# A change to a kernel

A Trainium2 kernel in Tile. Each change is traced through the code before it is run; then its result is given, and at the end why.

## The inputs

From the reference program:

~~~python
D_MODEL = 1024
BATCH = 1
SEQ = 256
DEPTH = 2
DEC_BATCH = 1
DEC_SEQ = 1024
PAST_LEN = 256
GRID_W = 64
N_EVEN = (DEPTH + 1) // 2
N_ODD = DEPTH // 2
EPS = 1e-6
ROPE_BASE = 10000.0
NEG_INF = -1e30
Q_BLOCK = 128
A_HEADS = 16
A_KV_HEADS = 4
A_HEAD_DIM = 64
A_WIDTH = A_HEADS * A_HEAD_DIM
A_KV_WIDTH = A_KV_HEADS * A_HEAD_DIM
WINDOW = 128
BLOCK = 128
B_HEADS = 4
B_HEAD_DIM = 256
B_WIDTH = B_HEADS * B_HEAD_DIM
B_CHUNK = 64
B_CONV = 3
C_HEADS = 16
C_NOPE = 64
C_ROPE = 32
C_VDIM = 64
C_Q_RANK = 384
C_KV_RANK = 256
C_WIDTH = C_HEADS * C_VDIM
AB_SIZES = [A_WIDTH, A_KV_WIDTH, A_KV_WIDTH, A_WIDTH, B_WIDTH, B_WIDTH, B_WIDTH, B_WIDTH, B_WIDTH, 4 * B_HEADS]
AB_IN = sum(AB_SIZES)
AB_SPLITS = [sum(AB_SIZES[:i + 1]) for i in range(len(AB_SIZES) - 1)]
C_SIZES = [C_Q_RANK, C_KV_RANK, C_ROPE, C_WIDTH]
C_IN = sum(C_SIZES)
C_SPLITS = [sum(C_SIZES[:i + 1]) for i in range(len(C_SIZES) - 1)]
kernel_name = "hybrid_dit_swa_mlstm_mla_step"
F32 = jnp.float32
~~~

The reference program's inputs, by name, type and shape:

~~~text
x_prompt: float32 [1, 256, 1024]
x_sample: float32 [1, 1024, 1024]
cache_a_k: float32 [1, 1, 256, 4, 64]
cache_a_v: float32 [1, 1, 256, 4, 64]
state_b_mem: float32 [1, 1, 2, 4, 256, 256]
state_b_norm: float32 [1, 1, 2, 4, 256]
state_b_max: float32 [1, 1, 2, 4]
cache_c_kv: float32 [1, 1, 256, 256]
cache_c_krope: float32 [1, 1, 256, 32]
c: float32 [1, 1024]
c_ctx: float32 [1024]
norm_g: float32 [2, 1024]
w_mod: float32 [2, 1024, 3072]
b_mod: float32 [2, 3072]
w_in_ab: float32 [1, 1024, 7696]
sink_a: float32 [1, 16]
conv_b: float32 [1, 3, 2048]
gate_bias_b: float32 [1, 16]
norm_b: float32 [1, 1024]
w_out_ab: float32 [1, 2048, 1024]
w_in_c: float32 [1, 1024, 1696]
q_norm_c: float32 [1, 384]
w_qb_c: float32 [1, 384, 1536]
kv_norm_c: float32 [1, 256]
w_kvb_c: float32 [1, 256, 2048]
w_out_c: float32 [1, 1024, 1024]
final_norm: float32 [1024]
~~~

## The kernel

This version passes the check below. Parts that the changes do not touch are left out, as marked.

~~~python
import itertools
from contextlib import ExitStack
from functools import partial
import numpy as np
import concourse.bass as bass
import concourse.tile as tile
from concourse import mybir
F32 = mybir.dt.float32
F32R = mybir.dt.float32r
BF16 = mybir.dt.bfloat16
AF = mybir.ActivationFunctionType
ALU = mybir.AluOpType
# ... lines 13 to 15 left out
D = 1024
# ... lines 17 to 20 left out
NT = T // 128
KD = D // 128
# ... lines 23 to 27 left out
def _rope_tables(n_tok, width, grid_w=64, base=10000.0):
    half = width // 4
# ... lines 30 to 33 left out
    cos = np.zeros((width, n_tok), f32)
    sin = np.zeros((width, n_tok), f32)
# ... lines 36 to 43 left out
    reps = 128 // width
# ... lines 45 to 65 left out
class Kern:
    def __init__(self, tc, I, O, dbg):
        self.tc, self.nc, self.I, self.O, self.dbg = tc, tc.nc, I, O, dbg
        self.uid = 0
    def nm(self, s):
        self.uid += 1
        return f"{s}_{self.uid}"
    def mm(self, out, lhsT, rhs, start, stop):
        return self.nc.tensor.matmul(out, lhsT, rhs, start=start, stop=stop)
# ... lines 75 to 77 left out
    def t(self, pool, shape, dt, tag, bufs=None):
        return pool.tile(shape, dt, tag=tag, name=self.nm(tag), **({"bufs": bufs} if bufs else {}))
    def set_psum(self, **banks):
        for p in getattr(self, "psum", {}).values():
            p.release()
        self.psum = {k: self.tc.alloc_tile_pool(name=self.nm("ps" + k), bufs=n, space=PSUM, reuse_waits="tile")
                     for k, n in banks.items()}
# ... lines 85 to 96 left out
    def dma(self, out, in_):
        f = lambda a: a.bitcast(F32) if a.dtype == F32R else a
        self.nc.sync.dma_start(f(out), f(in_))
    def dma_act(self, out, in_):
        self.nc.scalar.dma_start(out, in_)
def body(tc, I, O, dbg=None, stop_at=None):
    K = Kern(tc, I, O, dbg)
    with ExitStack() as ctx:
        K.const = ctx.enter_context(tc.tile_pool(name="const", bufs=1))
        K.dram = ctx.enter_context(tc.tile_pool(name="dram", bufs=1, space=DRAM))
        K.left = lambda n: tc.alloc_tile_pool(name=n, bufs=1, side="left", reuse_waits="tile")
        K.right = lambda n: tc.alloc_tile_pool(name=n, bufs=1, side="right", reuse_waits="tile")
        K.set_psum(S=6, T=2)
# ... lines 110 to 113 left out
def pipelined(gens, ahead):
    waiting = []
    for g in gens:
        for use in g:
            waiting.append(use)
            if len(waiting) > ahead:
                waiting.pop(0)()
            yield
    for use in waiting:
        use()
def setup_consts(K):
    nc, c = K.nc, K.const
    small = c.tile([128, 6, 128], F32, tag="small", name="small")
    K.dma(small, K.I["k_small"].rearrange("p (a f) -> p a f", a=6))
    K.small = small
    K.ident = small[:, 0, :]
    K.mbf = c.tile([128, 3, 128], BF16, tag="mbf", name="mbf")
    nc.vector.tensor_copy(K.mbf[:, 0, :], small[:, 0, :])
    nc.vector.tensor_copy(K.mbf[:, 1:3, :], small[:, 4:6, :])
    unit = c.tile([128, 5], F32, tag="unit", name="unit")
    nc.vector.memset(unit, 0.0)
    nc.vector.memset(unit[:, 1:2], 1.0)
    K.vpad = unit[:, 1:5].rearrange("p (a e) -> p a e", a=2)
    K.sel = [unit[:, 1:3], unit[:, 0:2]]
    K.mhalf = c.tile([128, 1], F32, tag="mhalf", name="mhalf")
    nc.vector.memset(K.mhalf, -0.5)
def setup_cond(K, sp):
    nc, c = K.nc, K.const
    K.condT = c.tile([128, 16], F32, tag="condT", name="condT")
    crow = sp.tile([16, 128], F32, tag="crow", name="crow")
    cth = sp.tile([16, 128], F32, tag="cth", name="cth")
    K.dma(crow[0:8, :], K.I["c"].rearrange("a (k p) -> (a k) p", p=128))
    K.dma(crow[8:16, :], K.I["c_ctx"].rearrange("(k p) -> k p", p=128))
    nc.scalar.activation(cth, crow, AF.Tanh, scale=0.5)
    nc.vector.scalar_tensor_tensor(crow, cth, 1.0, crow, ALU.add, ALU.mult)
    ps = K.ps()
    K.tr(ps[:, 0:16], crow)
    nc.vector.tensor_copy(K.condT, ps[:, 0:16])
    grow = sp.tile([16, 128], F32, tag="grow", name="grow")
    K.dma(grow, K.I["norm_g"].rearrange("l (k p) -> (l k) p", p=128))
    K.gcol = c.tile([128, 16], F32, tag="gcol", name="gcol")
    ps = K.ps()
    K.tr(ps[:, 0:16], grow)
    nc.vector.tensor_copy(K.gcol, ps[:, 0:16])
    brow = sp.tile([16, 128], F32, tag="brow", name="brow")
    K.dma(brow, K.I["b_mod"][0, 0:2 * D].rearrange("(k p) -> k p", p=128))
    K.bcol = sp.tile([128, 16], F32, tag="bcol", name="bcol")
    ps = K.ps()
    K.tr(ps[:, 0:16], brow)
    nc.vector.tensor_copy(K.bcol[:, 0:8], ps[:, 0:8])
    nc.vector.tensor_scalar(K.bcol[:, 8:16], ps[:, 8:16], 1.0, None, ALU.add)
    K.modd = [K.t(K.dram, [2, 3 * D], F32, f"modd{l}") for l in range(2)]
    K.A = [None, None]
    K.Bm = [None, None]
def mod_load(K, pool, k):
    ws = []
    for i in range(2):
        w = K.t(pool, [128, KD, 128], F32, "wm", 4)
        f = slice(i * D + k * 128, i * D + (k + 1) * 128)
        K.dma(w, K.I["w_mod"][0, :, f].rearrange("(k p) f -> p k f", p=128))
        ws.append(w)
    return ws
def mod_start(K, pool, k, ws):
    nc, l, c = K.nc, 0, K.const
    if k == 0:
        K.A[l], K.Bm[l] = [c.tile([128, 2, 8], F32, tag=f"{n}{l}", name=f"{n}{l}") for n in "AB"]
    ps = K.ps()
    for i in range(2):
        for j in range(KD):
            K.mm(ps[0:2, i * 128:(i + 1) * 128], K.condT[:, j:16:8], ws[i][:, j, :], j == 0, j == KD - 1)
    rows = K.t(pool, [2, 256], F32, "mrow", 3)
    nc.scalar.mul(rows, ps[0:2, 0:256], 0.5)
    def columns():
        pc = K.ps()
        for i in range(2):
            K.tr(pc[:, 2 * i:2 * i + 2], rows[:, i * 128:(i + 1) * 128])
        nc.vector.tensor_scalar(K.Bm[l][:, :, k], pc[:, 0:2], K.bcol[:, k:k + 1], None, ALU.add)
        nc.vector.tensor_scalar(K.A[l][:, :, k], pc[:, 2:4], K.bcol[:, 8 + k:9 + k], K.gcol[:, k:k + 1],
                                ALU.add, ALU.mult)
    return columns
def mod_ab(K, l, mv):
    nc, c = K.nc, K.const
    A = c.tile([128, 2, 8], F32, tag=f"A{l}", name=f"A{l}")
    B = c.tile([128, 2, 8], F32, tag=f"B{l}", name=f"B{l}")
    for cd in range(2):
        nc.vector.tensor_copy(B[:, cd, :], mv[:, cd, 0, :])
# ... lines 200 to 243 stand in the diff
    def load(self):
        if self.w is None:
            self.w = load_w(self.K, self.wp, self.K.I[self.src][0], self.cols, *self.size)
    def run(self):
        yield from self.fn(self.w)
def weave(main, n, side, total, lag=0):
    spent = 0
    for i in range(n):
        next(main, None)
        while spent * n < (i + 1 - lag) * total:
            spent += next(side, total)
    for _ in side:
        pass
class Dense:
    def __init__(self, blocks):
        self.blocks, self.mods, self.t = blocks, iter(()), -8
    def run(self, *args):
        for _ in self.stream(*args):
            pass
    def stream(self, n, step=0):
        for _ in range(n):
            b = self.blocks.pop(0)
            b.load()
            if self.blocks:
                self.blocks[0].load()
            for cost in b.run():
                self.t += cost if step else 0
                while step and self.t >= step:
                    next(self.mods, None)
                    self.t -= step
                yield cost
def mod_cols(K, l, sp):
    nc = K.nc
    rows = K.t(sp, [32, 128], F32, "modrow", 1)
    for a in range(2):
        K.dma(rows[a * 16:(a + 1) * 16, :], K.modd[l][a, 0:2 * D].rearrange("(k p) -> k p", p=128))
    ps = K.psT()
    K.tr(ps[:, 0:32], rows)
    mc = K.t(sp, [128, 32], F32, "modc", 1)
    nc.vector.tensor_copy(mc, ps[:, 0:32])
    mod_ab(K, l, mc.rearrange("p (c a k) -> p c a k", c=2, a=2))
def gate_rows(K, p, l):
    return [gate_row(K, p, l, cd, f"gate{cd}") for cd in range(2)]
def gate_row(K, p, l, cd, tag="gate"):
    t = K.t(p, [128, D], F32, tag, 1)
    K.dma(t, K.modd[l][cd:cd + 1, 2 * D:3 * D].to_broadcast([128, D]))
    return t
def rstd_of(K, pool, ss, n, eps, tag):
    nc = K.nc
    w = ss.shape[1]
    r = K.t(pool, [128, w], F32, tag, 4)
    nc.vector.tensor_scalar(r, ss, 1.0 / n, eps, ALU.mult, ALU.add)
    nc.gpsimd.tensor_tensor(r, r, K.mhalf.to_broadcast([128, w]), ALU.pow)
    return r
def hT_chunk(K, l, ci, xs_tiles, tmp_pool):
    nc = K.nc
    tok0, N = CHUNKS[ci]
    cd = 0 if ci < 2 else 1
    A, B = K.A[l], K.Bm[l]
    for k in range(KD):
        ps = K.psT()
        for i, xs in enumerate(xs_tiles):
            K.tr(ps[:, i * 128:(i + 1) * 128], xs[:, k * 128:(k + 1) * 128])
        t = K.t(tmp_pool, [128, 512], F32, "hT_t", 2)
        nc.vector.tensor_scalar(t[:, 0:N], ps[:, 0:N], A[:, cd, k:k + 1], B[:, cd, k:k + 1], ALU.mult, ALU.add)
        hh = K.hTh[ci][:, k, :]
        hl = K.hTl[ci][:, k, :]
        nc.scalar.copy(hh, t[:, 0:N])
        (nc.gpsimd if k % 3 == 2 else nc.vector).tensor_sub(hl, t[:, 0:N], hh.bitcast(F32))
def xT_tile(K, x, xT):
    for a in range(0, KD, 4):
        ps = K.psT()
        for k in range(4):
            K.tr(ps[:, k * 128:(k + 1) * 128], x[:, (a + k) * 128:(a + k + 1) * 128])
        dst, src = xT[:, a:a + 4, :], ps.rearrange("p (k t) -> p k t", k=4)
        if a:
            K.nc.vector.tensor_copy(dst, src)
        else:
            K.nc.scalar.copy(dst, src)
def xT_mod(K, l, ci, k, t):
    nc = K.nc
    cd = 0 if ci < 2 else 1
    hh, hl = K.hTh[ci][:, k, :], K.hTl[ci][:, k, :]
    nc.vector.tensor_scalar(t, t, K.A[l][:, cd, k:k + 1], K.Bm[l][:, cd, k:k + 1], ALU.mult, ALU.add)
    nc.scalar.copy(hh, t)
    (nc.gpsimd if (k + ci) % 2 else nc.vector).tensor_sub(hl, t, hh.bitcast(F32))
def norm_x(K, pool, x, bufs=5):
    nc = K.nc
    xs = K.t(pool, [128, D], F32, "xs", bufs)
    ss = K.t(pool, [128, 1], F32, "xss", 4)
    nc.scalar.activation(xs, x, AF.Square, accum_out=ss)
    r = rstd_of(K, pool, ss, D, EPS, "xr")
# ... lines 336 to 343 left out
def load_w(K, wp, src, cols, bufs=8, width=256, kt=2):
    nc = K.nc
    F = sum(n for _, n in cols)
    out = []
    for a in range(0, KD, kt):
        wf = K.t(wp, [128, kt, width], F32, "wf", 2)[:, :, 0:F]
        wh = K.t(wp, [128, kt, width], F32R, "wh", bufs)[:, :, 0:F]
        wl = K.t(wp, [128, kt, width], F32R, "wl", bufs)[:, :, 0:F]
# ... lines 352 to 359 left out
def proj_T(K, w, fs, ci, M=128):
    N = CHUNKS[ci][1]
    ps = K.ps()
    out = ps[0:M, 0:N]
    for k in range(KD):
# ... lines 365 to 369 left out
        K.mm(out, b, h, False, k == KD - 1)
    return ps
def proj_N(K, w, fs, F, tt):
    ci, i = chunk_of(tt)
    s = slice(i * 128, (i + 1) * 128)
    ps = K.ps()
    out = ps[:, 0:F]
    for k in range(KD):
        wh, wl = w[k]
        h, l = K.hTh[ci][:, k, s], K.hTl[ci][:, k, s]
        a, b = wh[:, fs:fs + F], wl[:, fs:fs + F]
        K.mm(out, h, a, k == 0, False)
        K.mm(out, h, b, False, False)
        K.mm(out, l, a, False, k == KD - 1)
    return ps
ROT16 = [(i + 16) % 32 for i in range(32)]
ROT8 = [(i // 16) * 16 + (i % 16 + 8) % 16 for i in range(32)]
def rope(K, pool, ps, P, tok0, N, tab, rot, eng=None):
    nc = K.nc
    t = K.t(pool, [128, 512], F32, "rp_t", 2)
    s = K.t(pool, [128, 512], F32, "rp_s", 2)
    nc.vector.tensor_mul(t[0:P, 0:N], ps[0:P, 0:N], tab[0:P, 0, tok0:tok0 + N])
    nc.vector.stream_shuffle(s[0:P, 0:N], ps[0:P, 0:N], rot)
    nc.gpsimd.tensor_mul(s[0:P, 0:N], s[0:P, 0:N], tab[0:P, 1, tok0:tok0 + N])
    (eng or nc.vector).tensor_add(t[0:P, 0:N], t[0:P, 0:N], s[0:P, 0:N])
    return t
def split_out(K, pool, src, P, N, scale, dh, dl, eng=None):
    nc = K.nc
    src = src[0:P, 0:N]
    h = K.t(pool, [128, 512], F32R, "so_h", 2)[0:P, 0:N]
    l = K.t(pool, [128, 512], F32R, "so_l", 2)[0:P, 0:N]
    if scale is None:
        nc.scalar.copy(h, src)
        (eng or nc.vector).tensor_sub(l, src, h.bitcast(F32))
    else:
        nc.scalar.mul(h, src, scale)
        nc.vector.scalar_tensor_tensor(l, src, scale, h.bitcast(F32), ALU.mult, ALU.subtract)
    K.dma(dh, h)
    K.dma(dl, l)
def vsplit_out(K, pool, src, ng, dst):
    nc = K.nc
    t = K.t(pool, [128, 512], F32R, "so_h", 2)[:, 0:ng * 128].rearrange("p (g a d) -> p g a d", g=ng, a=2)
    s = src.rearrange("p (g d) -> p g d", g=ng)
    nc.scalar.copy(t[:, :, 0, :], s)
    nc.vector.tensor_sub(t[:, :, 1, :], s, t[:, :, 0, :].bitcast(F32))
    K.dma(dst, t)
def silu2_out(K, pool, ps, N, dst, tag="sz_th"):
    nc = K.nc
    th = K.t(pool, [128, 512], F32, tag, 2)[:, 0:N]
    nc.scalar.activation(th, ps[:, 0:N], AF.Tanh, scale=0.5)
    nc.vector.scalar_tensor_tensor(th, th, 1.0, ps[:, 0:N], ALU.add, ALU.mult)
    K.dma(dst, th if len(dst.shape) == 2 else th.rearrange("p (c t) -> p c t", t=128))
def layer_ab(K):
    nc, I = K.nc, K.I
    left, right = K.left, K.right
    d = K.d = {}
    dram = lambda shape, dt, n: K.t(K.dram, shape, dt, n)
    d["vhl"] = dram([12, 128, 4, 128], F32R, "vhl")
    d["kh"], d["kl"] = [[dram([128, 1536], F32R, f"k{s}{j}") for j in range(2)] for s in "hl"]
    d["qh"], d["ql"] = [[dram([256, T], F32R, f"q{s}{g}") for g in range(4)] for s in "hl"]
    d["sza"] = [dram([256, T], F32, f"sza{g}") for g in range(4)]
    d["aT"] = [dram([KD, 128, 128], F32, f"aT{t}") for t in range(NT)]
    d["bT"] = [dram([KD, 128, 128], F32, f"bT{t}") for t in range(NT)]
    d["in"] = [dram([NT, 128, 1028], F32, f"in{h}") for h in range(4)]
    d["st"] = [dram([NT, 128, 1024], F32, f"st{h}") for h in range(4)]
    d["sd"] = [dram([NT, 128, 256], F32R, f"sd{h}") for h in range(4)]
    d["g"] = dram([4, NT, 2, 3, 128], F32, "grow")
    K.hTh, K.hTl = [], []
    hp = right("hT0")
    for ci, (t0, N) in enumerate(CHUNKS):
        K.hTh.append(hp.tile([128, KD, N], F32R, tag=f"hh{ci}", name=f"hTh{ci}"))
        K.hTl.append(hp.tile([128, KD, N], F32R, tag=f"hl{ci}", name=f"hTl{ci}"))
    wp = K.wp = right("w0")
    sp = left("start")
    setup_cond(K, sp)
    def load_x(tt):
        x = K.t(sp, [128, D], F32, "xin", 6)
        K.dma(x, x_src(K, tt))
        ss = K.t(sp, [128, 1], F32, "xss", 4)
        jk = K.t(sp, [128, D], BF16, "xjk", 1)
        nc.scalar.activation(jk, x, AF.Square, accum_out=ss)
        r = rstd_of(K, sp, ss, D, EPS, "xr")
# ... lines 452 to 458 stand in the diff
    done, ready, late = [], [], []
    def start_x(tt):
        x = load_x(tt)
        ci, i = chunk_of(tt)
        def rest():
            xT_tile(K, x, xT[ci][:, :, i * 128:(i + 1) * 128])
            if i == CHUNKS[ci][1] // 128 - 1:
                ready.append(ci)
                for j in done:
                    xT_mod(K, 0, ci, j, xT[ci][:, j, :])
        return rest
    def start_mod(k):
        ws = mod_load(K, sp, k)
        fin = mod_start(K, sp, k, ws)
        def rest():
            fin()
            done.append(k)
            for ci in ready:
                xT_mod(K, 0, ci, k, xT[ci][:, k, :])
        return rest
    xs, ks = iter(range(NT)), iter(range(KD))
    for n, a in enumerate("mxmxmxmxmxmxmxmxxx"):
        late.append(start_x(next(xs)) if a == "x" else start_mod(next(ks)))
        if n == 12:
            blocks[0].load()
        if len(late) > 2:
            late.pop(0)()
    for f in late:
        f()
    sp.release()
    gp = left("gates")
    tp = right("bproj")
# ... lines 491 to 517 stand in the diff
    K.dma(rtab, I["k_ropea"].rearrange("p (a t) -> p a t", a=2))
    blocks.append(DenseBlock(K, wp, [(O_KA, 256)], partial(a_keys, K), 6, 272))
    for g in range(4):
        blocks += a_proj(K, wp, g)
    weave(ml[3].first(), 10, dense.stream(2), 60)
    weave(ml[3].second(), 10, dense.stream(2), 2*30)
    bp.release()
    K.set_psum(D=2, mm=1, V=1, T=2)
    ap = left("att")
    a_sinks(K, ap)
    attn = pipelined([a_attn(K, ap, g) for g in range(4)], 2)
    banks = itertools.cycle((partial(K.bank, "mm"), K.psT, K.psT))
    def beside(n):
        K.ps = lambda: next(banks)()
        for i, cost in enumerate(dense.stream(5)):
            if i == n:
                del K.ps
            yield cost
    weave(attn, 21, beside(6), 150, 0)
    tp.release()
    wp.release()
    hp.release()
    p = right("wo1")
    w = I["w_out_ab"][0]
    ks = [8, 9, 10, 11, 12, 13, 14, 15, 0, 1, 2, 3]
    wt = load_wout(K, p, w, ks)
    K.y1 = [K.t(K.dram, [128, D], F32, f"y1_{t}") for t in range(NT)]
    K.y2 = [K.t(K.dram, [128, D], F32, f"y2_{t}") for t in range(NT)]
    gate = gate_rows(K, p, 0)
    def first_part(tts):
        for tt in tts:
            srcs = [(d["bT"][tt], 0, 6), (d["bT"][tt], 6, 8, d["aT"][tt], 0, 4)]
            K.dma(K.y1[tt], out_tile(K, p, srcs, wt, gate[0 if tt < 8 else 1], x_src(K, tt), 6))
            yield 1
    weave(attn, 4 * NT + 1 - 21, first_part(range(9)), 9, 7)
    K.ps = lambda: next(banks)()
    for _ in first_part(range(9, NT)):
        pass
    p.release()
    ap.release()
    gp.release()
    del K.ps
    K.set_psum(S=5, T=3)
    p = left("wo2")
    wt = load_wout(K, p, w, range(4, 8))
    hp = K.hp1 = right("hT1")
    K.hTh, K.hTl = [], []
    for ci, (t0, N) in enumerate(CHUNKS):
        K.hTh.append(hp.tile([128, KD, N], F32R, tag=f"hh{ci}", name=f"h1Th{ci}"))
        K.hTl.append(hp.tile([128, KD, N], F32R, tag=f"hl{ci}", name=f"h1Tl{ci}"))
    wp = K.w1 = right("w1")
    sp = right("cst")
    K.cblocks = c_blocks(K)
    K.cblocks[0].load()
    xst = []
    for tt in range(NT):
        if tt in (0, 8):
            gate = gate_row(K, p, 0, tt // 8)
        y = out_tile(K, p, [(d["aT"][tt], 4, 8)], wt, gate, K.y1[tt], 4, xb=2)
        K.dma(K.y2[tt], y)
        xst.append(norm_x(K, sp, y, 4))
        ci, i = chunk_of(tt)
        if i == CHUNKS[ci][1] // 128 - 1:
            hT_chunk(K, 1, ci, xst, sp)
            xst = []
    sp.release()
    p.release()
def load_wout(K, p, src, ks):
    nc = K.nc
    stage = [K.t(p, [128, D], F32, "o_y", 2) for _ in range(2)]
    out = [[p.tile([128, D], F32R, tag=f"{t}{i}", name=K.nm(t)) for t in ("woh", "wol")] for i in range(len(ks))]
    for i, (k, (wh, wl)) in enumerate(zip(ks, out)):
        wf = stage.pop(0) if stage else K.t(p, [128, D], F32, "o_y", 2)
        K.dma(wf, src[k * 128:(k + 1) * 128, :])
        nc.scalar.copy(wh, wf)
        (nc.gpsimd if i % 3 else nc.vector).tensor_sub(wl, wf, wh.bitcast(F32))
    return out
def out_tile(K, p, srcs, wt, gate, res, nk, each=None, xb=1, fast=False):
    nc = K.nc
    x = K.t(p, [128, D], F32, "o_x", xb)
    K.dma(x, res)
    y = K.t(p, [128, D], F32, "o_y", 2)
    parts = []
    for src in srcs:
# ... lines 602 to 612 left out
        parts += [(ah[:, k, :], al[:, k, :]) for k in range(n)]
    last = len(parts) - 1
    for n in range(2):
        sl = slice(n * 512, (n + 1) * 512)
        ps = K.ps()
        for i, ((ah, al), (wh, wl)) in enumerate(zip(parts, wt)):
# ... lines 619 to 627 left out
    nc, I, d, tp = K.nc, K.I, K.d, K.tp
    for tt in range(NT):
        ps = proj_N(K, wt, 0, 272, tt)
# ... lines 631 to 643 left out
    nc, I, d, tp, rtab = K.nc, K.I, K.d, K.tp, K.rtab
# ... lines 645 to 668 left out
def a_sinks(K, ap):
    nc = K.nc
    K.sink = ap.tile([128, 16], F32, tag="sink", name="sink")
    K.dma(K.sink, K.I["sink_a"].to_broadcast([128, 16]))
# ... lines 673 to 689 left out
def a_attn(K, ap, g):
# ... lines 691 to 701 left out
    for b in range(NT):
# ... lines 703 to 719 left out
        for pr in range(2):
# ... lines 721 to 724 left out
            for hi in range(2):
                h = 4 * g + 2 * pr + hi
                S = K.t(K.psum["D"], [128, 1024], F32, "D")
# ... lines 728 to 746 left out
def a_use(K, ap, PP, VA, kbs, off, sz, g, b):
    nc, d = K.nc, K.d
    av = K.psV()
    for i, kb in enumerate(kbs):
# ... lines 751 to 763 left out
    nc.vector.scalar_tensor_tensor(o[0:64], avv[0:64, :, 0, :], 0.5, o[0:64], ALU.mult, ALU.add)
    nc.vector.scalar_tensor_tensor(o[64:128], avv[64:128, :, 1, :], 0.5, o[64:128], ALU.mult, ALU.add)
    nc.gpsimd.tensor_mul(sz, o, sz)
    K.dma(d["aT"][b][2 * g:2 * g + 2].rearrange("j p t -> p j t"), sz)
def gates(K, pp, gp, gt):
    nc, I = K.nc, K.I
    cw = gp.tile([48, 128], F32, tag="cwr", name="cwr")
    K.dma(cw, I["conv_b"][0].rearrange("j (k p) -> (j k) p", p=128))
    K.cw = pp.tile([128, 3, 16], F32, tag="cw", name="cw")
    ps = K.psT()
# ... lines 774 to 779 left out
    K.nb = pp.tile([128, 8], F32, tag="nb", name="nb")
    ps = K.psT()
# ... lines 782 to 784 left out
    K.dma(gb, I["gate_bias_b"].to_broadcast([128, 16]))
    nc.vector.tensor_add(gt, gt, gb.unsqueeze(1).to_broadcast([128, NT, 16]))
# ... lines 787 to 800 left out
    nc.vector.tensor_scalar(z, e, 2.0, None, ALU.add)
# ... lines 802 to 805 left out
    nc.vector.tensor_scalar(s, z2, co[8], co[7], ALU.mult, ALU.add)
    for i in range(6, -1, -1):
        nc.vector.tensor_mul(s, s, z2)
        nc.vector.tensor_scalar(s, s, co[i], None, ALU.add)
# ... lines 810 to 836 left out
    nc.vector.tensor_tensor_scan(B[f, :], rst[f, :], LF[f, :], 0.0, ALU.mult, ALU.add)
    nc.vector.tensor_tensor_scan(B[b, ::-1], rst[b, ::-1], LF[b, ::-1], 0.0, ALU.mult, ALU.add)
    for lo, hi, ini in ((0, TS, True), (TS, T, False)):
        for rows, rev in ((f, False), (b, True)):
# ... lines 841 to 843 left out
            nc.vector.tensor_tensor_scan(v[0], v[1], v[2], m0[rows, :] if ini else 0.0, ALU.add, ALU.max)
# ... lines 845 to 847 left out
    mp = gp.tile([36, NT], F32, tag="mp", name="mp")
    mn = gp.tile([36, NT], F32, tag="mn", name="mn")
    bl = gp.tile([36, NT], F32, tag="bl", name="bl")
    for X in (mp, mn, bl):
# ... lines 852 to 858 left out
    nc.vector.tensor_copy(mp[f, 1:8], mn[f, 0:7])
    nc.vector.tensor_copy(mp[f, 0:1], m0[f, :])
    nc.vector.tensor_copy(mp[f, 9:10], mn[f, 8:9])
    nc.vector.tensor_copy(mp[b, 0:7], mn[b, 1:8])
    nc.vector.tensor_copy(mp[b, 7:8], m0[b, :])
    nc.vector.tensor_copy(mp[b, 8:9], mn[b, 9:10])
# ... lines 865 to 868 left out
    bc = lambda X: X.unsqueeze(2).to_broadcast([36, NT, 128])
    r3 = lambda X: X.rearrange("p (c t) -> p c t", t=128)
    nc.vector.tensor_add(r3(wi), r3(u), bc(mp))
# ... lines 872 to 876 left out
    nc.vector.tensor_add(dl, dl, mp)
# ... lines 878 to 887 left out
    K.w0 = pp.tile([128, 2, 4, NT], F32, tag="w0b", name="w0b")
    for a in range(2):
        K.dma(K.w0[:, a], d["w0"][32 * a:32 * a + 4, :].rearrange("h c -> (h c)").unsqueeze(0)
                          .to_broadcast([128, 4 * NT]).rearrange("p (h c) -> p h c", h=4))
    yield
    K.cols = []
    for nm, src in (("cv", v), ("cws", ws), ("cem", M)):
        col = pp.tile([128, NT, 36], F32, tag=nm, name=nm)
        ps = K.psT()
# ... lines 897 to 900 left out
def b_proj(K, wp, tp, h):
    nc, d = K.nc, K.d
    def qk_block(qk, wt):
        for j in range(2):
# ... lines 905 to 915 left out
            for t0, n, o in ((0, TS, 1), (TS, TP, TS + 3)):
                xv = x[:, t0:t0 + n]
                nc.gpsimd.tensor_scalar(xv, pre[:, o:o + n], cw[:, 1:2], 1.0, ALU.mult, ALU.mult)
                nc.vector.scalar_tensor_tensor(xv, pre[:, o - 1:o - 1 + n], cw[:, 0:1], xv, ALU.mult, ALU.add)
                nc.vector.scalar_tensor_tensor(xv, pre[:, o + 1:o + 1 + n], cw[:, 2:3], xv, ALU.mult, ALU.add)
            nc.scalar.activation(th, x, AF.Tanh, scale=1.0 if qk == 0 else 16.0)
            nc.vector.scalar_tensor_tensor(x, th, 1.0, x, ALU.add, ALU.mult)
# ... lines 923 to 949 left out
def mlstm(K, bp, h):
    nc, I, d = K.nc, K.I, K.d
# ... lines 952 to 960 left out
    def prep(c, dr, kT, qT, um, km, sd):
# ... lines 962 to 972 left out
        nc.vector.tensor_mul(um, S[:, 0:128].unsqueeze(1).to_broadcast([128, 2, 128]), um)
        nc.scalar.copy(sd[:, :, 0, :], um)
        nc.vector.tensor_sub(sd[:, :, 1, :], um, sd[:, :, 0, :].bitcast(F32))
    def step(c, dr, sample, first, last, other, turn=False):
# ... lines 977 to 984 left out
        K.dma(g[:, i:], d["g"][h, c, dr, i:].unsqueeze(0).to_broadcast([128, 3 - i, 128]))
# ... lines 986 to 1010 left out
        zero = first and not sample
        K.mm(out, sl, vh, False, zero)
        key = (dr, sample)
        if first:
            st[key] = new_state(dr, sample)
        C = st[key]
        if not zero:
            qw = K.t(bp, [128, 2, 128], F32, "qw", 2)
            nc.gpsimd.tensor_mul(qw, qT, g[:, 2, :].unsqueeze(1).to_broadcast([128, 2, 128]))
# ... lines 1020 to 1031 left out
        if not (sample and last):
# ... lines 1033 to 1037 left out
            dC = [K.psS() for _ in range(2)]
# ... lines 1039 to 1043 left out
            for j in range(2):
                if zero:
                    nc.vector.tensor_copy(C[:, j, :], dC[j][:, 0:258])
                else:
                    nc.vector.scalar_tensor_tensor(C[:, j, :], C[:, j, :], K.w0[:, dr, h, c:c + 1], dC[j][:, 0:258],
                                                   ALU.mult, ALU.add)
# ... lines 1050 to 1060 left out
        nc.vector.scalar_tensor_tensor(hh, out[:, 0:256], r[:, 0:1], sf[:, 256:512], ALU.mult, ALU.add)
        nc.vector.scalar_tensor_tensor(hh, tho, 1.0, hh, ALU.add, ALU.mult)
# ... lines 1063 to 1073 left out
    def first():
        for i in range(4):
            step(i, 0, True, i == 0, False, True, i == 3)
            yield
            step(7 - i, 1, True, i == 0, False, True, i == 3)
            if i == 1:
                yield
                step(8, 0, False, True, False, True)
                yield
                step(9, 1, False, True, False, True)
            yield
    def second():
        for i in range(4, 8):
            step(i, 0, True, False, i == 7, False, i == 4)
            yield
            step(7 - i, 1, True, False, i == 7, False, i == 4)
            if i == 5:
                yield
                step(9, 0, False, False, True, False)
                yield
                step(8, 1, False, False, True, False)
                for dr in range(2):
                    C = st[(dr, False)]
                    K.dma(K.O["new_state_b_mem"][0, 0, dr, h].rearrange("(j p) e -> p j e", p=128), C[:, :, 0:256])
                    K.dma(K.O["new_state_b_norm"][0, 0, dr, h].rearrange("(j p e) -> p j e", p=128, e=1),
                          C[:, :, 256:257])
            yield
    return first, second
class Mlstm:
    def __init__(self, K, bp, h):
        self.first, self.second = mlstm(K, bp, h)
QSC = float((64 + 32) ** -0.5)
def c_blocks(K):
# ... lines 1107 to 1110 left out
    d["sz"] = [dram([128, T], F32, f"csz{j}") for j in range(8)]
    d["aT"] = [dram([KD, 128, 256], F32, f"caT{c}") for c in range(5)]
    def z_block(z, wt):
        for ci, (t0, N) in enumerate(CHUNKS):
            for j in range(2):
                ps = proj_T(K, wt, j * 128, ci)
                silu2_out(K, K.w1, ps, N, d["sz"][2 * z + j][:, t0:t0 + N])
                yield 5
    def u_block(b, wt):
        for ci, (t0, N) in enumerate(CHUNKS):
            for i in range(N // 128):
                tt = t0 // 128 + i
                ps = proj_N(K, wt, 0, 336, tt)
                K.nc.scalar.copy(K.u[tt][:, b * 336:b * 336 + 336], ps[:, 0:336])
                if b:
                    u_norm(K, tt)
                yield 4
            if b:
                k_rope(K, ci)
    block = lambda o, n, f: DenseBlock(K, K.w1, [(o, n)], f, 5, 336, src="w_in_c")
    z = [block(672 + 256 * i, 256, partial(z_block, i)) for i in range(4)]
    u = [block(336 * i, 336, partial(u_block, i)) for i in range(2)]
    return [z[0]] + u + z[1:]
def u_norm(K, tt):
    nc, u, p = K.nc, K.u[tt], K.cu
    ss = K.t(p, [128, 2], F32, "uss", 3)
    jk = K.t(p, [128, 384], F32, "ujk", 1)
    nc.scalar.activation(jk, u[:, 0:384], AF.Square, accum_out=ss[:, 0:1])
    nc.scalar.activation(jk[:, 0:256], u[:, 384:640], AF.Square, accum_out=ss[:, 1:2])
    r = K.t(p, [128, 2], F32, "ur", 3)
    nc.vector.tensor_scalar(r[:, 0:1], ss[:, 0:1], 1.0 / 384, EPS, ALU.mult, ALU.add)
    nc.vector.tensor_scalar(r[:, 1:2], ss[:, 1:2], 1.0 / 256, EPS, ALU.mult, ALU.add)
    nc.gpsimd.tensor_tensor(r, r, K.mhalf.to_broadcast([128, 2]), ALU.pow)
    nc.vector.tensor_scalar(u[:, 0:384], u[:, 0:384], r[:, 0:1], None, ALU.mult)
    nc.vector.tensor_scalar(u[:, 384:640], u[:, 384:640], r[:, 1:2], None, ALU.mult)
    if tt >= 8:
        rows = slice((tt - 8) * 128, (tt - 7) * 128)
        K.dma(K.O["new_cache_c_krope"][0, 0, rows, :], u[:, 640:672])
        cko = K.t(p, [128, 256], F32, "cko", 1)
        nc.vector.tensor_mul(cko, u[:, 384:640], K.kvb)
        K.dma(K.O["new_cache_c_kv"][0, 0, rows, :], cko)
def k_rope(K, ci):
    t0, N = CHUNKS[ci] if ci < 3 else (0, 256)
    pt = K.psT()
    for i in range(N // 128):
        K.tr(pt[0:32, i * 128:(i + 1) * 128], K.cc[:, i, 256:288] if ci == 3 else K.u[t0 // 128 + i][:, 640:672])
    src = rope(K, K.cu, pt, 32, t0, N, K.rtab, ROT8) if ci < 2 else pt
    o = (0, 512, 1280, 1024)[ci]
    split_out(K, K.cu, src[0:32, 0:N], 32, N, None, *[K.dc["kr"][s][:, o:o + N] for s in range(2)])
def split_sb(K, src, h, l, scale=None):
    nc = K.nc
    if scale is None:
        nc.scalar.copy(h, src)
        nc.vector.tensor_sub(l, src, h.bitcast(F32))
    else:
        nc.scalar.mul(h, src, scale)
        nc.vector.scalar_tensor_tensor(l, src, scale, h.bitcast(F32), ALU.mult, ALU.subtract)
def layer_c(K):
    nc, I, d = K.nc, K.I, K.dc
    left, right = K.left, K.right
    cu = K.cu = left("cu")
    qnr = cu.tile([5, 128], F32, tag="qnr", name="qnr")
    K.dma(qnr[0:3, :], I["q_norm_c"].rearrange("a (k p) -> (a k) p", p=128))
    K.dma(qnr[3:5, :], I["kv_norm_c"].rearrange("a (k p) -> (a k) p", p=128))
    K.kvb = cu.tile([128, 256], F32, tag="kvb", name="kvb")
    K.dma(K.kvb, I["kv_norm_c"].to_broadcast([128, 256]))
    K.rtab = cu.tile([128, 2, TS], F32, tag="rtabc", name="rtabc")
    K.cc = cu.tile([128, 2, 288], F32, tag="cc", name="cc")
    K.u = [cu.tile([128, 672], F32, tag=f"u{t}", name=f"u{t}") for t in range(NT)]
    dense = Dense(K.cblocks)
    dense.run(1)
    K.dma(K.rtab, I["k_ropec"].rearrange("p (a t) -> p a t", a=2))
    K.dma(K.cc[:, :, 0:256], I["cache_c_kv"][0, 0].rearrange("(a p) f -> p a f", p=128))
    K.dma(K.cc[:, :, 256:288], I["cache_c_krope"][0, 0].rearrange("(a p) f -> p a f", p=128))
    ncol = cu.tile([128, 5], F32, tag="ncol", name="ncol")
    ps = K.psT()
    K.tr(ps[:, 0:5], qnr)
    nc.vector.tensor_scalar(ncol[:, 0:3], ps[:, 0:3], QSC, None, ALU.mult)
    nc.vector.tensor_copy(ncol[:, 3:5], ps[:, 3:5])
    dense.run(2)
# ... lines 1191 to 1197 stand in the diff
    K.w1.release()
    K.hp1.release()
    lp = right("lat")
    cq = [[lp.tile([128, 3, N], F32R, tag=f"cq{s}{c}", name=f"cq{s}{c}") for c, (_, N) in enumerate(CHUNKS)]
          for s in range(2)]
    ckv = [[lp.tile([128, 2, 512], F32R, tag=f"ckv{s}{c}", name=f"ckv{s}{c}") for c in range(3)] for s in range(2)]
    wp = right("cw")
    sets = [right("ckv0"), right("cvr")]
    C = Mla(K, wp, cq, ckv)
    C.add_set(sets[0])
    C.weights_v(0)
    C.weights(0)
    sp = left("cqr")
    wr = [sp.tile([128, 3, 512], F32R, tag=f"wr{s}", name=f"wr{s}") for s in range(2)]
    for k in range(3):
        v = [t[:, k, :].rearrange("p (h c) -> p h c", h=16) for t in wr]
        nc.scalar.copy(v[0], wq[:, k, :, 64:96])
        nc.gpsimd.tensor_sub(v[1], wq[:, k, :, 64:96], v[0].bitcast(F32))
    for ci, (t0, N) in enumerate(CHUNKS):
        for k in (0, 1, 2, 3, 4):
            pt = K.psT()
            for i in range(N // 128):
                K.tr(pt[:, i * 128:(i + 1) * 128], K.u[t0 // 128 + i][:, k * 128:(k + 1) * 128])
            if k < 3:
                dst = [t[ci][:, k, :] for t in cq]
            else:
                o = 256 if ci == 2 else 0
                dst = [t[ci][:, k - 3, o:o + N] for t in ckv]
            split_sb(K, pt[:, 0:N], *dst, scale=ncol[:, k:k + 1])
        if ci == 2:
            for k in range(2):
                pt = K.psT()
                for i in range(2):
                    K.tr(pt[:, i * 128:(i + 1) * 128], K.cc[:, i, k * 128:(k + 1) * 128])
                split_sb(K, pt[:, 0:256], *[t[2][:, k, 0:256] for t in ckv])
        for q in range(4):
            ps = K.ps()
            C.products(ps[:, 0:N], [t[:, :, q * 128:(q + 1) * 128] for t in wr], [t[ci] for t in cq], 3)
            src = rope(K, cu, ps, 128, t0, N, K.rtab, ROT8) if ci < 2 else ps
            split_out(K, cu, src[:, 0:N], 128, N, None, *[d["qr"][s][q][:, t0:t0 + N] for s in range(2)],
                      eng=nc.gpsimd if q + ci < 3 and ci < 2 else None)
    sp.release()
    cu.release()
    ap = C.ap = left("catt")
    C.add_queries(ap)
    C.add_values(ap, sets[1])
    for c in range(3):
        C.keys(0, c)
    C.queries(0, 0)
    for c in range(3):
        for i in range(2):
            C.values(0, c, i)
    C.add_set(ap)
    K.set_psum(S=3, T=3, V=1, mm=1)
    for p in range(7):
        C.pair(p, C.fill(p))
    fin = {}
    def start_fin():
        for pool in (sets[1], sets[0], wp, lp):
            pool.release()
        p = fin["p"] = right("fin")
        fin["w"] = load_wout(K, p, I["w_out_c"][0], range(KD))
        fin["fn"] = p.tile([128, D], F32, tag="fn", name="fn")
        K.dma(fin["fn"], I["final_norm"].unsqueeze(0).to_broadcast([128, D]))
    def out(tt):
        p = fin["p"]
        if tt in (0, 8):
            fin["gate"] = gate_row(K, p, 1, tt // 8)
        src = d["aT"][tt // 2][:, :, (tt % 2) * 128:(tt % 2) * 128 + 128]
        dst = K.O["y_sample"][0, tt * 128:(tt + 1) * 128] if tt < 8 else K.O["y_prompt"][0, (tt - 8) * 128:(tt - 7) * 128]
        ss = K.t(p, [128, 4], F32, "fss", 3)
        def square(sl, y, x):
            nc.scalar.activation(x[:, sl], y[:, sl], AF.Square, accum_out=ss[:, sl.start // 512:sl.start // 512 + 1])
        y = out_tile(K, p, [(src, 0, 4), (src, 4, 8)], fin["w"], fin["gate"], K.y2[tt], 4, square, fast=tt == NT - 1)
        nc.vector.tensor_add(ss[:, 2:3], ss[:, 0:1], ss[:, 1:2])
        r = rstd_of(K, p, ss[:, 2:3], D, EPS, "fr")
        for n in range(0, D, 512):
            sl = slice(n, n + 512)
            nc.vector.scalar_tensor_tensor(y[:, sl], y[:, sl], r[:, 0:1], fin["fn"][:, sl], ALU.mult, ALU.mult)
            K.dma(dst[:, sl], y[:, sl])
# ... lines 1278 to 1280 left out
    K.ps = K.psS
    for tt in range(4, NT):
        out(tt)
    fin["p"].release()
    ap.release()
class Mla:
    SLOTS = ((3, 4, 5), (0, 1, 2), (3, 5, 0), (4, 6, 1), (0, 2, 4), (3, 5, 1), (4, 6, 3), (0, 2, 1))
    def __init__(self, K, wp, cq, ckv):
        self.K, self.wp, self.cq, self.ckv = K, wp, cq, ckv
        self.w, self.KV, self.Q, self.queue = {}, [], [], []
        self.wv = {}
        self.use, self.ahead, self.tail = self.uses(), 0, None
    def add_set(self, pool):
        K, kr, n = self.K, self.K.dc["kr"], len(self.KV)
# ... lines 1295 to 1308 left out
    def add_queries(self, pool):
        K = self.K
        for c, (_, N) in enumerate(CHUNKS):
# ... lines 1312 to 1317 left out
        K, wp, nc = self.K, self.wp, self.K.nc
# ... lines 1319 to 1330 left out
        K, wp, nc = self.K, self.wp, self.K.nc
# ... lines 1332 to 1349 left out
        ps = self.K.ps()
        self.products(ps, self.w[p][1], [t[c] for t in self.ckv], 2)
        self.spread(ps, self.KV[p % 2], slice(c * 512, (c + 1) * 512))
    def values(self, q, c, i):
        K = self.K
        ps = K.ps()
# ... lines 1356 to 1363 left out
        K, (t0, N) = self.K, CHUNKS[ci]
        ps = K.ps()
# ... lines 1366 to 1381 left out
    def pair(self, p, fill):
        n = 0
        for _ in self.scores(p):
            self.ahead += 1
            if self.ahead > 6 and self.use_step():
# ... lines 1387 to 1394 left out
    def use_step(self):
        if next(self.use) == "empty":
            return False
        self.ahead -= 1
        return True
    def scores(self, p):
        K, nc, ap, keys = self.K, self.K.nc, self.ap, self.KV[p % 2]
# ... lines 1402 to 1467 left out
    def uses(self):
        K, nc = self.K, self.K.nc
        pending = None
        o = sz = None
        while True:
# ... lines 1473 to 1483 left out
            for i in range(0, nk, 2):
# ... lines 1485 to 1496 left out
                def pending(i=i, ph=ph, pl=pl, av=av, p=p, par=par, t0=t0, kb0=kb0, nk=nk, o=o, sz=sz):
# ... lines 1498 to 1506 left out
                    nc.vector.scalar_tensor_tensor(o[r], av[r, 0:256], 0.5, o[r], ALU.mult, ALU.add)
# ... lines 1508 to 1512 left out
_INS = ["x_prompt", "x_sample", "cache_a_k", "cache_a_v", "state_b_mem", "state_b_norm", "state_b_max", "cache_c_kv",
        "cache_c_krope", "c", "c_ctx", "norm_g", "w_mod", "b_mod", "w_in_ab", "sink_a", "conv_b", "gate_bias_b",
# ... lines 1515 to 1519 left out
def kernel(**inputs):
# ... lines 1521 to 1523 left out
    arrays, I, O = {}, {}, {}
# ... lines 1525 to 1528 left out
        I[n] = nc.dram_tensor(f"in_{n}", a.shape, mybir.dt.from_np(a.dtype), kind="ExternalInput").ap()
# ... lines 1530 to 1534 left out
    return tuple(r.results[0][f"out_{n}"] for n, _ in _OUTS)
~~~

## The check

Each version is built for the chip and then run in the instruction-level simulator with its race detector on. The run must end, and the outputs must be finite and agree with the reference within bounds. A version can fail by a data race, a semaphore race, a deadlock, NaN or inf, wrong values, a read of memory that it has not written, or a refusal by the build. The simulator fills memory that was never written with NaN and refuses most reads of bytes that still belong to an earlier tile. Tile gives a tile its slot at its first write; tiles of one tag take their slots in the order in which the code first writes them, while other ready work may be reordered; a deadlock over slots is found when the kernel is built.

## Change 1, to the kernel above

~~~diff
--- before.py
+++ after.py
@@ -200,44 +200,46 @@
         nc.vector.scalar_tensor_tensor(A[:, cd, :], mv[:, cd, 1, :], 1.0, K.gcol[:, l * 8:(l + 1) * 8],
                                        ALU.add, ALU.mult)
     K.A[l], K.Bm[l] = A, B
+MODW = 512
 def mod_steps(K, p, blocks, ahead):
     nc = K.nc
-    parts = [(l, f, k) for l, f in blocks for k in range(0, KD, 2)]
+    parts = [(l, f, k) for l, f in blocks for k in range(KD)]
     asked = []
     def ask():
         if parts:
             l, f, k = parts.pop(0)
-            w = K.t(p, [128, 2, 128], F32, "mw", ahead)
-            K.dma(w, K.I["w_mod"][l, k * 128:(k + 2) * 128, f:f + 128].rearrange("(k p) f -> p k f", p=128))
+            w = K.t(p, [128, MODW], F32, "mw", ahead)
+            K.dma(w, K.I["w_mod"][l, k * 128:(k + 1) * 128, f:f + MODW])
             asked.append(w)
     def total(l, f, acc):
         ps = K.ps()
         for cd in range(2):
-            K.mm(ps[0:2, 0:128], K.sel[cd], acc[:, cd], cd == 0, cd == 1)
-        bm = K.t(p, [2, 128], F32, "bmod", 2)
-        K.dma(bm, K.I["b_mod"][l:l + 1, f:f + 128].to_broadcast([2, 128]))
-        nc.vector.scalar_tensor_tensor(bm, ps[0:2, 0:128], 0.5, bm, ALU.mult, ALU.add)
-        K.dma(K.modd[l][:, f:f + 128], bm)
+            K.mm(ps[0:2, 0:MODW], K.sel[cd], acc[:, cd], cd == 0, cd == 1)
+        bm = K.t(p, [2, MODW], F32, "bmod", 1)
+        K.dma(bm, K.I["b_mod"][l:l + 1, f:f + MODW].to_broadcast([2, MODW]))
+        nc.vector.scalar_tensor_tensor(bm, ps[0:2, 0:MODW], 0.5, bm, ALU.mult, ALU.add)
+        K.dma(K.modd[l][:, f:f + MODW], bm)
     for _ in range(ahead):
         ask()
     late = None
     for l, f in blocks:
-        acc = K.t(p, [128, 2, 128], F32, "macc", 2)
-        for k in range(0, KD, 2):
+        acc = K.t(p, [128, 2, MODW], F32, "macc", 2)
+        for k in range(KD):
             w = asked.pop(0)
-            for i in range(2):
-                for cd in range(2):
-                    c = K.condT[:, cd * KD + k + i:cd * KD + k + i + 1]
-                    if k + i == 0:
-                        nc.vector.tensor_scalar(acc[:, cd], w[:, i], c, None, ALU.mult)
-                    else:
-                        nc.vector.scalar_tensor_tensor(acc[:, cd], w[:, i], c, acc[:, cd], ALU.mult, ALU.add)
+            for cd in range(2):
+                c = K.condT[:, cd * KD + k:cd * KD + k + 1]
+                if k == 0:
+                    nc.vector.tensor_scalar(acc[:, cd], w, c, None, ALU.mult)
+                else:
+                    nc.vector.scalar_tensor_tensor(acc[:, cd], w, c, acc[:, cd], ALU.mult, ALU.add)
             ask()
-            if late and k == 6:
+            if late and k == 5:
                 late()
+                late = None
             yield
         late = partial(total, l, f, acc)
-    late()
+    if late:
+        late()
 class DenseBlock:
     def __init__(self, K, wp, cols, fn, *size, src="w_in_ab"):
         self.K, self.wp, self.cols, self.fn, self.size, self.src, self.w = K, wp, cols, fn, size, src, None
@@ -452,7 +454,7 @@
         nc.vector.tensor_scalar(x, x, r[:, 0:1], None, ALU.mult)
         return x
     gt = K.const.tile([128, NT, 16], F32, tag="gt", name="gt")
-    mods = [(0, 2 * D + f) for f in range(0, D, 128)] + [(1, f) for f in range(0, 2 * D, 128)]
+    mods = [(0, 2 * D + f) for f in range(0, D, MODW)] + [(1, f) for f in range(0, 2 * D, MODW)]
     blocks = [DenseBlock(K, wp, [(O_VA, 256), (O_G, 16)], partial(a_values, K, gt), 6, 272)]
     dense = Dense(blocks)
     xT = [sp.tile([128, KD, N], F32, tag=f"xT{ci}", name=f"xT{ci}") for ci, (_, N) in enumerate(CHUNKS)]
@@ -491,27 +493,22 @@
     for h in range(4):
         blocks += b_proj(K, wp, tp, h)
     mp = left("mod")
-    dense.mods = mod_steps(K, mp, mods[:14], 4)
+    dense.mods = mod_steps(K, mp, mods, 4)
     K.tp = gtp = left("gtmp")
     dense.run(1, 3)
     weave(gates(K, gp, gtp, gt), 5, dense.stream(1, 3), 30)
     dense.run(4, 3)
     for _ in dense.mods:
         pass
+    mod_cols(K, 1, mp)
     gtp.release()
     mp.release()
     K.set_psum(S=3, mm=2, V=1, T=2)
     bp = left("mls")
     ml = [Mlstm(K, bp, h) for h in range(4)]
-    mp = left("mod2")
-    dense.mods = mod_steps(K, mp, mods[14:], 2)
     for h in range(3):
-        weave(ml[h].first(), 10, dense.stream(3, 8), 90)
-        weave(ml[h].second(), 10, dense.stream(2, 8), 60)
-    for _ in dense.mods:
-        pass
-    mod_cols(K, 1, mp)
-    mp.release()
+        weave(ml[h].first(), 10, dense.stream(3), 90)
+        weave(ml[h].second(), 10, dense.stream(2), 60)
     tp.release()
     tp = K.tp = right("aproj")
     rtab = K.rtab = tp.tile([128, 2, TS], F32, tag="rtab", name="rtab")
@@ -1191,7 +1188,7 @@
     k_rope(K, 3)
     wq = cu.tile([128, 3, 16, 96], F32, tag="wq", name="wq")
     K.dma(wq, I["w_qb_c"][0].rearrange("(k p) (h c) -> p k h c", p=128, c=96))
-    dense.mods = mod_steps(K, cu, [(1, 2 * D + f) for f in range(0, D, 128)], 6)
+    dense.mods = mod_steps(K, cu, [(1, 2 * D + f) for f in range(0, D, MODW)], 3)
     dense.run(3, 2.5)
     for _ in dense.mods:
         pass
~~~

### Trace

1. Hunks in order.
   - `mod_steps`: blocks of 128 columns become blocks of `MODW = 512`. `mw` becomes [128,512], `bmod` [2,512] with 1 slot instead of 2, and `macc` [128,2,512] with 2 slots. There is one k per step, `late` fires at k == 5, and it is cleared afterwards.
   - `layer_ab`: the `mods` list is built in steps of 512.
   - The whole list now runs in pool `mod` with 4 `mw` slots. `mod_cols(K, 1, mp)` moves ahead of `gtp.release()`. Pool `mod2` and the step argument 8 go.
   - `layer_c`: the gate columns of layer 1 run from pool `cu` in 512-wide blocks, with 3 `mw` slots.

2. Block coverage. `range(0, D, MODW)` gives f = 2048 and 2560 for layer 0. `range(0, 2 * D, MODW)` gives f = 0, 512, 1024, 1536 for layer 1. In `layer_c`, f = 2048 and 2560 for layer 1. `gate_rows(K, p, 0)` reads `modd[0][:, 2048:3072]`, `mod_cols(K, 1, ...)` reads `modd[1][:, 0:2048]`, and the last gate rows read `modd[1][:, 2048:3072]`. Each range is written in full, so no column is left out.

3. Loop by hand. Four `ask()` calls take k = 0..3 of block 0.
   - Trip k = 0 pops the first tile, runs `tensor_scalar` into `acc[:, 0]` and `acc[:, 1]`, then asks for k = 4. That tile is the fifth of tag `mw` and takes the slot whose two readers are already written.
   - Trip k = 4 of block 0 asks for k = 0 of block 1; the pop order equals the ask order.
   - On the last trips `parts` is empty and `ask()` does nothing, while `asked` still holds exactly the tiles left. There are 6 × 8 = 48 pops against 48 asks.
   - The condition column is `cd * 8 + k`, within the 16 columns of `condT`.

4. Does `late = None` lose a block? Block 0 reaches k == 5 with `late` None and skips. Block 1 at k == 5 runs total(block 0) and clears. `late = partial(total, l, f, acc)` then sets block 1, and so on; block 5 is closed by the final `if late: late()`. Every block is totalled once. The two draining loops `for _ in dense.mods: pass` reach that final call even when the paced steps have not.

5. Slots of `macc` and `bmod`. Block 2's first `macc` write needs block 0's slot; block 0's matmuls were written at k == 5 of block 1, so the wait points backwards. With one `bmod` slot, total(n+1)'s load waits for total(n)'s store. Both are on the sync queue with the store written first, and nothing between them depends on the later load. No cycle appears.

6. The matmul: `K.mm(ps[0:2, 0:MODW], K.sel[cd], acc[:, cd], cd == 0, cd == 1)`. The output is 512 fp32 columns, exactly 2 KiB, and the moving operand is 128×512. The Trainium skill's PSUM page allows 512 fp32 per bank and its TensorE page 512 moving columns. `sel[0]` is `unit[:, 1:3]` = (1, 0) and `sel[1]` is `unit[:, 0:2]` = (0, 1), so rows 0 and 1 receive the two conditions. The first matmul starts the group and the second adds; the single tensor input from PSUM of the following `scalar_tensor_tensor` is legal.

7. The moved `mod_cols`. It reads `modd[1]`, a tracked DRAM tile, after the drain wrote all four blocks. It writes `modrow` and `modc` in `mp`, which is still open, and `A1`/`B1` in `const`, which outlive `mp`. The release order `gtp` then `mp` keeps the left side last-in first-out, and `mls` follows. With `mod2` gone, `dense.stream(3)` has step 0, so the `while step and ...` loop never runs. This closes.

8. Space in pool `mod`. `mw` is 8192, `macc` 8192, `bmod` 2048, `modrow` 512, `modc` 128: 19,072 B against 4096 + 2048 + 1024 = 7168 B before. Beside it stand `gates`, `gtmp` and `bproj`, whose tiles are mostly in left-out lines, so this total cannot be formed.

9. Space in `layer_c`. Question: does `cu`, 7168 B larger, still fit beside `hT1` and `w1`, which are released only after `dense.run(3, 2.5)` and the drain? Bytes per partition, with small tiles padded to 32:
   - `const`: small 3072, mbf 768, unit 32, mhalf 32, condT 64, gcol 64, A/B of two layers 256, gt 640 = 4928.
   - `hT1`: 2 × 8 × 1280 × 4 = 81,920.
   - `w1` with size (5, 336), kt 2: wf 2 × 2688 = 5376, wh 13,440, wl 13,440, `sz_th` 2 × 2048 = 4096; sum 36,352.
   - `cu` fixed tiles: qnr 512, kvb 1024, rtabc 8192, cc 2304, u 10 × 2688 = 26,880, ncol 32, wq 18,432 = 57,376.
   - `cu` work tiles: uss 96, ujk 1536, ur 96, cko 1024, rp_t, rp_s, so_h and so_l 4096 each = 19,136.
   - `cu` mod tiles before: mw 6 × 1024 = 6144, macc 2048, bmod 1024 = 9216. After: mw 3 × 2048 = 6144, macc 2 × 4096 = 8192, bmod 2048 = 16,384.

   Before: 4928 + 81,920 + 36,352 + 57,376 + 19,136 + 9216 = 208,928. After: 216,096.

10. The limit. The Trainium skill's SBUF page gives 224 KiB active per partition less 16 KiB of descriptor scratch, about 208 KiB = 212,992 B. The version before stood 4064 B under it; the new one is 3104 B over.
    - Could the parts avoid overlapping? `K.w1.release()` and `K.hp1.release()` come after the drain. The larger `macc` and `bmod` are used by that drain and by the dense run reading `hT1` through `w1`, so the extents stand together. `cu` holds all its tags until `cu.release()`.
    - Could reduced tag sizes help? `mw` was cut to 3 slots, which only holds it level; the growth is 6144 in `macc` and 1024 in `bmod`.

11. Test of the limit on another phase. In the opening phase, `start` is xin 24,576, xjk 2048, xT 40,960, wm 16,384, mrow 3072, four row tiles 2048, and small tiles 320: 89,408. With `hT0` 81,920, `w0` at 6 × 272 width 30,464 and const 4928 the sum is 206,720. It also sits just below 212,992, consistent with that limit. The construction of `nc` is in left-out lines, so a different scratch reservation cannot be excluded from the print.

12. Weighing. Indexing, slot order, matmul shape and the moved `mod_cols` all close. The one finding is the space of step 9, independent of schedule and met while building. The `mod` pool growth of step 8 adds a second, unsummed pressure of the same kind. The forecast is that the build refuses the kernel for lack of SBUF space, with the reservation that the scratch size is not printed.

Verdict before the run: the build refuses it (chance of passing: 30 in 100).

### Result

The version was refused by the build.

~~~text
ValueError: Not enough space for pool "cu" with 90.71875 kb per partition, max_allocated=0 in MemoryType.SB. There was 87.53125 kb per partition left
  Pool allocated at kernel.py:107
  line 1530, in kernel: body(tc, I, O)
  line 104, in body: with ExitStack() as ctx:
~~~

## Trying a fix

Steps 9 and 10 found this. Their terms for pool "cu" sum to 57,376 + 19,136 + 16,384 = 92,896 B, the message's 90.71875 kb. 87.53125 kb, or 89,632 B, was left, so 3264 B must go; one 4096 B `macc` slot supplies that.

~~~diff
--- before.py
+++ after.py
@@ -224,5 +224,7 @@
     late = None
     for l, f in blocks:
-        acc = K.t(p, [128, 2, MODW], F32, "macc", 2)
+        if late:
+            late()
+        acc = K.t(p, [128, 2, MODW], F32, "macc", 1)
         for k in range(KD):
             w = asked.pop(0)
@@ -234,7 +236,4 @@
                     nc.vector.scalar_tensor_tensor(acc[:, cd], w, c, acc[:, cd], ALU.mult, ALU.add)
             ask()
-            if late and k == 5:
-                late()
-                late = None
             yield
         late = partial(total, l, f, acc)
~~~

Pool "cu" falls to 88,800 B, 832 B under what was left, and pool "mod" shrinks by 4096 B too. With one `macc` slot, the previous block's two matmuls are now written before the next block's first write, so the slot wait points backwards. Every block is still totalled once, the last by the final call. The residual risks are a later pool in left-out lines and the moved point at which `total` takes its PSUM tile. Chance of passing: 86 in 100.

The patched version was refused by the build.

~~~text
ValueError: Not enough space for pool "cqr" with 12 kb per partition, max_allocated=0 in MemoryType.SB. There was 9.0625 kb per partition left
  Pool allocated at kernel.py:107
  line 1529, in kernel: body(tc, I, O)
  line 104, in body: with ExitStack() as ctx:
~~~

### A second try, on top of the first

The first fault is gone: "cu" was placed. Its patch fell short of a second one that it hid. Pool "cqr" holds `wr`, two [128, 3, 512] tiles of 6144 B, the message's 12 kb, and 9.0625 kb, or 9280 B, was left: 3008 B short. The change set this off through the `mod_steps(K, cu, ...)` line: it puts `mw` 6144, `macc` 4096 and `bmod` 2048 into "cu", 12,288 B against 9216 B before. They are dead after the drain, yet "cu" holds them until `cu.release()`, past "cqr". A repair must take at least 3008 B from "cu" while "cqr" stands. A left pool of their own, released after the drain, takes all 12,288 B and keeps `MODW` and three `mw` slots; narrower blocks would give up the 512 columns.

~~~diff
--- before.py
+++ after.py
@@ -1188,8 +1188,10 @@
     wq = cu.tile([128, 3, 16, 96], F32, tag="wq", name="wq")
     K.dma(wq, I["w_qb_c"][0].rearrange("(k p) (h c) -> p k h c", p=128, c=96))
-    dense.mods = mod_steps(K, cu, [(1, 2 * D + f) for f in range(0, D, MODW)], 3)
+    mp = left("cmod")
+    dense.mods = mod_steps(K, mp, [(1, 2 * D + f) for f in range(0, D, MODW)], 3)
     dense.run(3, 2.5)
     for _ in dense.mods:
         pass
+    mp.release()
     K.w1.release()
     K.hp1.release()
~~~

During the dense run "cu" takes 76,512 B and "cmod" 12,288 B, the 88,800 B that already fitted with 832 B to spare. After the release, 9280 + 12,288 = 21,568 B stand free for the 12,288 B of "cqr". The left side stays last-in first-out. "cqr" reuses bytes of finished tiles, whose waits point backwards. The pools that follow "cu" are as before the change. What remains is an unseen ordering fault beyond the build. Chance of passing: 90 in 100.

The patched version passed the check.

The build and the whole check pass; the patched version was not run on a chip. The patch cures the fault: the tiles need fewer bytes at once. It gives up the second `macc` slot in both calls, an overlap. The second cause's "must take at least 3008 B from "cu"" is too narrow: any pool open beside "cqr" could have supplied those bytes.

## Why change 1 failed

The rule, from both messages: a pool must fit in the bytes per partition left beside the pools still open, and a pool keeps all its tags until its release, dead tiles included. It applies anew wherever a pool opens, so the dense run and the weight phase after it each set a limit on `cu`. Before the change the mod tiles took 9216 B: `cu`, at 85,728 B, had 3904 B to spare in the dense run, but `cqr` only 64 B.

On a chip. The build refuses this version, so no program exists and nothing reaches a chip.

The trace in hindsight. The forecast was right, and step 9 decided it: its `cu` entries add up to the message's figure to the byte. Step 10 is false in "3104 B over", which is 3264 B, and in "4064 B under it", which is 3904 B. The 160 B lie outside `cu`, in the other pools or the limit, which the print does not settle. Steps 9 to 11 summed the dense run and the opening phase but not the phase in which `cqr` stands beside `cu`, so step 12's "The one finding" missed the tighter limit. Steps 8 and 12 left the total beside `mod` unsummed. The patched version builds with 512 columns and 4 `mw` slots there but one `macc` slot, so it shows that 14,976 B fit, not the 19,072 B of step 8.

To carry over. When a helper that allocates tiles gets wider blocks, add up slots times bytes for every tag in each pool that calls it, not just the tag whose slot count was cut, beside the pools open at that call and beside each pool opened later, until the caller's pool is released.
